# A change to a kernel

A Trainium2 kernel in Tile. Each change is traced through the code before it is run; then its result is given, and at the end why.

## The inputs

From the reference program:

~~~python
D_MODEL = 1024
BATCH = 1
SEQ = 512
DEPTH = 1
GRID_W = 64
CTX_LEN = 256
F_GROUP_W = 128
F_WIDTH = D_MODEL // 2
F_GROUPS = F_WIDTH // F_GROUP_W
D_INNER = (3 * D_MODEL) // 2
SSD_HEAD_DIM = 64
SSD_HEADS = D_INNER // SSD_HEAD_DIM
SSD_GROUPS = 4
D_STATE = 128
CONV_W = 3
CHUNK = 128
CONV_CH = D_INNER + 2 * SSD_GROUPS * D_STATE
N_BRANCH = 2
P_IN = F_WIDTH + D_INNER + CONV_CH + 2 * SSD_HEADS + N_BRANCH * D_MODEL
N_EXPERTS = 16
EC_FACTOR = 2
EXPERT_FF = D_MODEL
N_MOD = 6
RMS_EPS = 1e-6
kernel_name = "hybrid_fnet_ssd_ec_moe_dit_block"
_drawn_inputs = setup_inputs
def setup_inputs(seed: int = 0) -> dict:
    key = jax.random.key(seed)
    ks = jax.random.split(key, 32)
    nrm = lambda k, shape, s: jax.random.normal(k, shape, jnp.float32) * s
    L = DEPTH
    dt0 = jnp.exp(jax.random.uniform(ks[12], (L, 2, SSD_HEADS), jnp.float32, np.log(1e-3), np.log(1e-1)))
    return {
        'x': nrm(ks[0], (BATCH, SEQ, D_MODEL), 1.0),
        'c': nrm(ks[1], (BATCH, D_MODEL), 1.0),
        'ctx': nrm(ks[2], (BATCH, CTX_LEN, D_MODEL), 1.0),
        'c_ctx': nrm(ks[3], (D_MODEL,), 1.0),
        'w_mod': nrm(ks[4], (L, D_MODEL, N_MOD * D_MODEL), 0.5 * D_MODEL ** -0.5),
        'b_mod': nrm(ks[5], (L, N_MOD * D_MODEL), 0.02),
        'norm_mix_pre': 1.0 + nrm(ks[6], (L, D_MODEL), 0.05),
        'norm_mix_post': 1.0 + nrm(ks[7], (L, D_MODEL), 0.05),
        'norm_ffn_pre': 1.0 + nrm(ks[8], (L, D_MODEL), 0.05),
        'norm_ffn_post': 1.0 + nrm(ks[9], (L, D_MODEL), 0.05),
        'w_in': nrm(ks[10], (L, D_MODEL, P_IN), D_MODEL ** -0.5),
        'conv_w': nrm(ks[11], (L, CONV_W, CONV_CH), CONV_W ** -0.5),
        'conv_b': nrm(ks[13], (L, CONV_CH), 0.02),
        'dt_bias': dt0 + jnp.log(-jnp.expm1(-dt0)),
        'a_log': jnp.log(jax.random.uniform(ks[14], (L, 2, SSD_HEADS), jnp.float32, 1.0, 16.0)),
        'd_skip': 1.0 + nrm(ks[15], (L, SSD_HEADS), 0.1),
        'ssd_norm': 1.0 + nrm(ks[16], (L, D_INNER), 0.05),
        'w_fourier': nrm(ks[17], (L, F_WIDTH, D_MODEL), F_WIDTH ** -0.5),
        'w_ssd_out': nrm(ks[18], (L, D_INNER, D_MODEL), D_INNER ** -0.5),
        'b_gate': nrm(ks[19], (L, N_BRANCH, D_MODEL), 0.1),
        'w_out': nrm(ks[20], (L, D_MODEL, D_MODEL), D_MODEL ** -0.5),
        'w_router': nrm(ks[21], (L, D_MODEL, N_EXPERTS), D_MODEL ** -0.5),
        'w_e_gate': nrm(ks[22], (L, N_EXPERTS, D_MODEL, EXPERT_FF), D_MODEL ** -0.5),
        'w_e_up': nrm(ks[23], (L, N_EXPERTS, D_MODEL, EXPERT_FF), D_MODEL ** -0.5),
        'w_e_down': nrm(ks[24], (L, N_EXPERTS, EXPERT_FF, D_MODEL), EXPERT_FF ** -0.5),
    }
def setup_inputs(seed=0):
    import zlib
    import numpy as np
    out = dict(_drawn_inputs(seed))
    spreads = {}
    factors = {'c_ctx': 2.756, 'norm_ffn_post': 3.822}
    for name, (base, spread) in spreads.items():
        noise = np.random.default_rng([zlib.crc32(name.encode()), seed]).standard_normal(out[name].shape)
        drawn = base * np.exp(spread * noise) if base else spread * noise
        out[name] = __import__('jax').numpy.asarray(drawn.astype(out[name].dtype))
    for name, factor in factors.items():
        out[name] = (out[name] * factor).astype(out[name].dtype)
    return out
~~~

## The kernel

This version passes the check below. Parts that the changes do not touch are left out, as marked.

~~~python
from contextlib import ExitStack
import numpy as np
import concourse.bass as bass
import concourse.tile as tile
from concourse import mybir
from concourse._compat import with_exitstack
F32 = mybir.dt.float32
F32R = mybir.dt.float32r
BF16 = mybir.dt.bfloat16
I32 = mybir.dt.int32
AF = mybir.ActivationFunctionType
ALU = mybir.AluOpType
AX = mybir.AxisListType
P = 128
T = 512
TC = 256
D = 1024
KT = 8
G = 4
HG = 6
NH = 24
NCH = 4
NE = 16
CAP = 64
EPS = 1e-6
NEG = -1e30
_COLS = {}
def _col_layout():
    off = 0
    for name, n in (("gain1", 8), ("bsh1", 8), ("bsc1", 8), ("bmod2", 32), ("post1", 8), ("pre2", 8),
                    ("post2", 8), ("cw0", 20), ("cw1", 20), ("cw2", 20), ("cb", 20), ("ssdn", 12),
                    ("bgate", 16), ("dskip", 12), ("cc", 16)):
        _COLS[name] = (off, n)
        off += n
    return off
_NCOL = _col_layout()
WARM = 36
CUTS = ((0, 1024, 2048), (0, 1024, 2048), (0, 1024, 2048), (0, 512, 1024, 1536, 2048))
WARM0 = (24, 4, 8)
PAT = ["sfsfsfsfsfsfsfss"] * 4
ND = 4 * 258 + 2 * P + 257
def _ap(ap, offset, dims):
    return bass.AP(tensor=ap.tensor, offset=ap.offset + offset, ap=dims)
@with_exitstack
def block_kernel(ctx: ExitStack, tc: tile.TileContext, a: dict, out: bass.AP):
    nc = tc.nc
    sync, act, dve, pool, pe = nc.sync, nc.scalar, nc.vector, nc.gpsimd, nc.tensor
    engines = {e.engine for e in (act, dve, pool, pe)}
    cp = ctx.enter_context(tc.tile_pool(name="const", bufs=1))
    sp = ctx.enter_context(tc.tile_pool(name="slab", bufs=1))
    tp = ctx.enter_context(tc.tile_pool(name="tmp", bufs=2))
    dp = ctx.enter_context(tc.tile_pool(name="dscr", bufs=1, space=bass.MemoryType.DRAM))
    pm = ctx.enter_context(tc.tile_pool(name="pmm", bufs=5, space=bass.MemoryType.PSUM))
    ps = ctx.enter_context(tc.tile_pool(name="psd", bufs=3, space=bass.MemoryType.PSUM))
    def S(name, slot):
        return sp.tile([P, 2048], F32, name=name, tag=f"S{slot}")
    def MM(name):
        return pm.tile([P, 512], F32, name=name, tag="mm")
    def SD(name):
        return ps.tile([P, 512], F32, name=name, tag="sd")
    def R(ap):
        return ap.bitcast(F32R)
    def v(t, off, *dims):
        n = int(np.prod(dims))
        s = t[:, off:off + n]
        if len(dims) == 2:
            return s.rearrange("p (a b) -> p a b", b=dims[1])
        if len(dims) == 3:
            return s.rearrange("p (a b c) -> p a b c", b=dims[1], c=dims[2])
        return s
    def in_order(first, engines=engines):
        ins = nc.cur_bb.bb.instructions
        k = next(k for k in reversed(range(len(ins))) if ins[k] is first)
        last = {}
        for i in ins[k:]:
            if i.engine in engines:
                if i.engine in last:
                    tc.add_manual_dep(i, last[i.engine].name,
                                      mybir.DependencyInfo(mybir.DependencyClass.NoSync, mybir.DependencyReason.DATA),
                                      reason="order")
                last[i.engine] = i
    def hold(begin, anchors):
        for i in nc.cur_bb.bb.instructions[begin:]:
            for a in anchors:
                if i.engine == a.engine:
                    tc.add_manual_dep(i, a.name, mybir.DependencyInfo(mybir.DependencyClass.NoSync, mybir.DependencyReason.DATA),
                                      reason="order")
    cols = cp.tile([P, _NCOL], F32, name="cols")
    def col(name, i=0, n=1):
        o, m = _COLS[name]
        return cols[:, o + i:o + i + n]
    xT = [S(f"xT{i}", i) for i in range(2)]
    for i in range(4):
        sync.dma_start(xT[i // 2][:, 1024 * (i % 2):1024 * (i % 2) + 1024], a["xT"][i // 2][:, 1024 * (i % 2):1024 * (i % 2) + 1024])
        if i == 0:
            sync.dma_start(cols, a["cols"])
    misc = S("misc", 20)
    rowc = misc[:, 1952:2048]
    wmod = []
    wav = []
    def load_wave(j):
        w = S(f"wmod{j}", 5 + j % 3)
        sync.dma_start(w, a["wmod1"][j])
        wmod.append(w)
        w = S(f"wav{j}", 21 + j % 2)[:, 0:640]
        sync.dma_start(w, a["w_wave"][j])
        wav.append(w)
    load_wave(0)
    cT = S("cT", 3)
    sync.dma_start(cT, a["ctxT"])
    sync.dma_start(rowc, a["rowc"])
    mats = cp.tile([P, 2 * P + 64], F32, name="mats")
    ones, ident = mats[:, 0:P], mats[:, P:2 * P]
    iota = mats[:, 2 * P:2 * P + 64]
    dts_ = S("dts", 19)
    U, L, SLs, SUs = [dts_[:, 1536 + P * i:1536 + P * i + P] for i in range(4)]
    pool.memset(ones, 1.0)
    for m, sgn, base, op in ((ident, 1, 0, ALU.is_equal), (U, 1, 0, ALU.is_ge), (L, -1, 0, ALU.is_ge),
                             (SLs, -1, -1, ALU.is_ge), (SUs, 1, -1, ALU.is_ge)):
        pool.affine_select(out=m, in_=ones, pattern=[[sgn, P]], compare_op=op, fill=0.0, base=base,
                           channel_multiplier=-sgn)
    pool.iota(iota, pattern=[[1, 64]], base=0, channel_multiplier=0, allow_small_or_imprecise_dtypes=True)
    Ub = cp.tile([P, P], BF16, name="Ub")
    onesb = cp.tile([P, P], BF16, name="onesb")
    zerob = cp.tile([P, P], BF16, name="zerob")
    pool.memset(zerob, 0.0)
    pool.tensor_copy(Ub, U)
    pool.tensor_copy(onesb, ones)
    sel = cp.tile([P, 2], F32, name="sel")
    dve.tensor_add(sel, ident[:, 0:2], ident[:, 32:34])
    dve.tensor_add(sel, sel, ident[:, 64:66])
    dve.tensor_add(sel, sel, ident[:, 96:98])
    act.activation(misc[:, 1280:1281], ones[:, 0:1], AF.Silu)
    cc = v(misc, 1024, 8, 32)
    pool.memset(cc, 0.0)
    act.activation(cc[:, :, 0:2], col("cc", 0, 16).rearrange("p (k e) -> p k e", e=2), AF.Silu)
    rs = S("rs", 18)
    rtok = cp.tile([P, 4, 6], F32, name="rtok")
    pss = MM("pss")
    prs = MM("prs")
    wc_ps = [SD(f"w0c_{i}") for i in range(2)]
    def rstd_tok(y, ssum, m, t, n):
        dve.tensor_scalar(m, ssum, 1.0 / n, EPS, op0=ALU.mult, op1=ALU.add)
        newton(y, m, t)
    def newton(y, m, t, between=()):
        fill = iter(between)
        def step(f, *args, **kw):
            f(*args, **kw)
            next(fill, lambda: None)()
        def myy():
            if y.shape[-1] == 1:
                step(dve.scalar_tensor_tensor, t, y, m, y, op0=ALU.mult, op1=ALU.mult)
            else:
                step(dve.tensor_mul, t, y, m)
                step(dve.tensor_mul, t, t, y)
        step(dve.tensor_scalar, y.bitcast(I32), m.bitcast(I32), -0.5, float(0x5F1FFFF9), op0=ALU.mult, op1=ALU.add)
        myy()
        step(dve.tensor_scalar, t, t, -0.703952253, 0.703952253 * 2.38924456, op0=ALU.mult, op1=ALU.add)
        step(dve.tensor_mul, y, y, t)
        myy()
        step(dve.tensor_scalar, m, t, 0.375, -1.25, op0=ALU.mult, op1=ALU.add)
        step(dve.tensor_mul, t, t, m)
        dve.scalar_tensor_tensor(y, t, 1.875, y, op0=ALU.add, op1=ALU.mult)
        for f in fill:
            f()
    def bcast_rows(dst, src, n):
        for c in range(n):
            pe.matmul(dst[:, 128 * c:128 * c + 128], lhsT=src[:, c:c + 1].to_broadcast([P, P]), rhs=ident,
                      start=True, stop=True)
    zero = rs[:, 1536:1792].bitcast(BF16)
    pool.memset(rs[:, 1536:1792], 0.0)
    def sum_squares(pss, src, slots, w):
        q = [S(f"sq{w}{i}", slots[i]) for i in range(len(src))]
        sq = [t[:, 1024 * k:1024 * k + 1024] for t in q for k in range(2)]
        n = len(sq) - 1
        for i, p in enumerate(sq):
            act.activation(p, src[i // 2][:, 1024 * (i % 2):1024 * (i % 2) + 1024], AF.Square)
            for h in range(512, w - 1, -256) if w == 256 else (512,):
                dve.tensor_add(p[:, 0:h], p[:, 0:h], p[:, h:2 * h])
            if 0 < i < n:
                dve.tensor_add(sq[0][:, 0:w], sq[0][:, 0:w], p[:, 0:w])
        for c in range(w // 128):
            for k in (0, n):
                pe.matmul(pss[:, c:c + 1], lhsT=sq[k][:, 128 * c:128 * c + 128], rhs=ones[:, 0:1], start=(k == 0), stop=(k == n))
    bsc1p = dts_[:, 1392:1400]
    dve.tensor_scalar_add(bsc1p, col("bsc1", 0, 8), 1.0)
    gps = SD("gps")
    modc = v(dts_, 1400, 8, 4)
    def gemv(j, between=()):
# ... lines 190 to 197 left out
        gsb = tp.tile([P, 256], F32, name=f"gsb{j}", tag="xw")
        act.copy(gsb, gps[:, 0:256])
        for s in range(2):
            pe.matmul(gps[:, 256 + 4 * j + 2 * s:258 + 4 * j + 2 * s], lhsT=gsb[:, 128 * s:128 * s + 128], rhs=sel,
                      start=True, stop=True)
        dve.tensor_scalar_add(modc[:, j, 0:2], gps[:, 256 + 4 * j:258 + 4 * j], col("bsh1", j))
        dve.tensor_scalar(modc[:, j, 2:4], gps[:, 258 + 4 * j:260 + 4 * j], bsc1p[:, j:j + 1], col("gain1", j),
                          op0=ALU.add, op1=ALU.mult)
    rsb = rs[:, 0:768]
    wl_ps = [MM(f"w0_{i}") for i in range(5)]
    def warm(dst, n):
        for _ in range(n):
            pe.matmul(dst, lhsT=zerob, rhs=zerob[:, None, :].to_broadcast([P, 4, P]), start=True, stop=True)
    def split(hi, lo, src):
        act.copy(hi, src)
        dve.tensor_sub(lo, src, hi.bitcast(F32))
    wavs = {}
    def wave_weights(j):
        wavs[j] = S(f"wavs{j}", (8, 9, 17)[j % 3])
        split(R(wavs[j][:, 0:640]), R(wavs[j][:, 640:1280]), wav[j])
    warm(wl_ps[4], 1)
    first = nc.cur_bb.bb.instructions[-1]
    warm(wl_ps[4], WARM0[0])
    sum_squares(pss, xT, (2, 4), 512)
    rstd_tok(rtok[:, 0, 0:4], pss[:, 0:4], rtok[:, 1, 0:4], rtok[:, 2, 0:4], D)
    wave_weights(0)
    gemv(0, (lambda: warm(wl_ps[4], WARM0[1]), lambda: bcast_rows(prs, rtok[:, 0, 0:4], 4),
             lambda: act.copy(rsb[:, 0:512], prs)))
    warm(wl_ps[4], WARM0[2])
    hhi = [S(f"hhi{i}", 10 + i) for i in range(2)]
    hlo = [S(f"hlo{i}", 12 + i) for i in range(2)]
    chi, clo = S("chi", 14), S("clo", 15)
    def HH(kt):
        return R(v(hhi[kt // 4], 512 * (kt % 4), 512))
    def HL(kt):
        return R(v(hlo[kt // 4], 512 * (kt % 4), 512))
    def CH(kt):
        return R(v(chi, 256 * kt, 256))
    def CL(kt):
        return R(v(clo, 256 * kt, 256))
    def make_h(j):
        xs = v(xT[j // 4], 512 * (j % 4), 512)
        dve.tensor_mul(xs, xs, rsb[:, 0:512])
        dve.tensor_scalar(xs, xs, modc[:, j, 2:3], modc[:, j, 0:1], op0=ALU.mult, op1=ALU.add)
        act.copy(HH(j), xs)
        dve.tensor_sub(HL(j), xs, HH(j).bitcast(F32))
    def make_c(j):
# ... lines 245 to 257 left out
        dve.tensor_sub(CL(j), cs, CH(j).bitcast(F32))
    def mm3(dst, wh, wl, kt, hi, lo, nk=KT, start=True, stop=True):
        pe.matmul(dst, lhsT=wh, rhs=hi, start=(kt == 0 and start), stop=False)
        pe.matmul(dst, lhsT=wh, rhs=lo, start=False, stop=False)
        pe.matmul(dst, lhsT=wl, rhs=hi, start=False, stop=(kt == nk - 1 and stop))
    def conv(psum, ct, dst, rows, width):
        with tc.high_priority():
            act.activation(dst, psum, AF.Identity, bias=col("cb", ct), scale=col("cw1", ct))
            d3 = dst.rearrange("p (r w) -> p r w", w=width)
            p3 = psum.rearrange("p (r w) -> p r w", w=width)
            dve.scalar_tensor_tensor(d3[:, :, 1:width], p3[:, :, 0:width - 1], col("cw0", ct), d3[:, :, 1:width],
                                     op0=ALU.mult, op1=ALU.add)
            dve.scalar_tensor_tensor(d3[:, :, 0:width - 1], p3[:, :, 1:width], col("cw2", ct), d3[:, :, 0:width - 1],
                                     op0=ALU.mult, op1=ALU.add)
            act.activation(dst, dst, AF.Silu)
    CT_OF = lambda g, i: g * 3 + i if i < 3 else (12 + g if i == 3 else 16 + g)
    raw = []
    def wtile(idx, slot=None):
        if not raw:
            raw.append(S("raw", 7))
        w = raw[0][:, 1024 * (idx % 2):1024 * (idx % 2) + 1024]
        sync.dma_start(w, a["w_rest"][idx])
        hl = S(f"whl{idx}", (9, 18)[idx % 2] if slot is None else slot)
        with tc.high_priority():
            split(R(hl[:, 0:1024]), R(hl[:, 1024:2048]), w)
        return R(hl[:, 0:1024]), R(hl[:, 1024:2048])
    def proj_tile(idx, lat, ctxp=None):
        whi, wlo = wtile(idx)
        for kt in range(KT):
            wh = whi[:, 128 * kt:128 * kt + 128]
            wl = wlo[:, 128 * kt:128 * kt + 128]
            mm3(lat, wh, wl, kt, HH(kt), HL(kt))
            if ctxp is not None:
                mm3(ctxp, wh, wl, kt, CH(kt), CL(kt))
    A = [S("A0", 16)]
    wc = [wc_ps[i // 2][:, 256 * (i % 2):256 * (i % 2) + 256] for i in range(4)]
    def wave_ctx(j):
        make_c(j)
        for i in range(4):
            wh, wl = R(wavs[j][:, 128 * i:128 + 128 * i]), R(wavs[j][:, 640 + 128 * i:768 + 128 * i])
            mm3(wc[i], wh, wl, j, CH(j), CL(j), start=False, stop=(i % 2 == 1))
# ... lines 299 to 318 left out
    B = [S("B0", 17)]
    def conv_group(g, i, lat, ctxp):
        dst = A[g][:, 512 * i:512 * i + 512] if i < 4 else B[g][:, 0:512]
        conv(lat, CT_OF(g, i), dst, 8, 64)
        for k in range(len(ctxp)):
            j = i + 1 - len(ctxp) + k
            conv(ctxp[k], CT_OF(g, j), B[g][:, 512 + 256 * j:768 + 256 * j], 1, 256)
# ... lines 326 to 335 left out
    for p, hi, lo, n in ((pdt, HH, HL, 512), (pdc, CH, CL, 256)):
        for kt in range(KT):
# ... lines 338 to 340 left out
    with tc.high_priority():
# ... lines 342 to 362 left out
        NT = 6
# ... lines 364 to 379 left out
        for k, (m, lo) in enumerate(((U, 0), (L, 24), (SLs, 0), (SUs, 24))):
# ... lines 381 to 390 left out
        pk = v(pt, 192, 2, 48)
# ... lines 392 to 405 left out
        rowd = dp.tile([2, 96, 128], F32, name="rowd")
        sync.dma_start(rowd.rearrange("d c t -> c d t"), rowsb.rearrange("c (d t) -> c d t", d=2))
    def run(work):
        for _ in work:
            pass
    def ssd(g):
        X = A[g]
# ... lines 413 to 425 left out
        H = lambda d, c: Hs[d][:, 384 * c:384 * c + 384]
        def weighted(w, c, name):
            t = tp.tile([P, 384], F32, name=name, tag="xw")
            dve.tensor_tensor(t.rearrange("p (h q) -> p h q", h=HG),
                              tok(c)[:, 0:384].rearrange("p (h q) -> p h q", h=HG),
                              w[:, :, None].to_broadcast([P, HG, 64]), op=ALU.mult)
            return t
# ... lines 433 to 453 left out
        cb = tp.tile([P, 512], F32, name=f"cb{g}", tag="cb")
# ... lines 455 to 479 left out
        def products(c, parts):
            py = SD(f"py{g}{c}")
            for b, (mk, rb) in enumerate(parts):
                for hb in range(3):
                    h = 3 * b + hb
                    i, j = divmod(h, 2)
                    for k, (l, r) in enumerate(((tok(c), mk), (H(0, c), rb[:, 0]), (H(1, c), rb[:, 1]))):
                        pe.matmul(py[64 * j:64 * j + 64, 128 * i:128 * i + 128], lhsT=l[:, 64 * h:64 * h + 64], rhs=r[:, hb],
                                  start=(k == 0), stop=(k == 2))
            yv = X[:, 0:1536].rearrange("p (i t) -> p i t", i=3)[:, :, 128 * c:128 * c + 128]
            dve.tensor_add(yv, yv, v(py, 0, 3, 128))
# ... lines 491 to 500 left out
    def zgate(g, base):
        for i in range(3):
            p = MM(f"z{g}{i}")
            proj_tile(base + i, p)
            sz = tp.tile([P, 512], F32, name=f"sz{g}{i}", tag="sz")
# ... lines 506 to 508 left out
            sq = tp.tile([P, 512], F32, name=f"sq{g}{i}", tag="sz")
# ... lines 510 to 531 left out
    mod2 = cp.tile([P, 32], F32, name="mod2")
    def mod_cols(ps_):
        for p in ps_:
            w = S(f"wm2_{p}", 21 + p % 2)
            sync.dma_start(w, a["wmod2"][p])
            for s in range(2):
                wv = w[:, 1024 * s:1024 * s + 1024]
                dve.scalar_tensor_tensor(wv, wv, 1.0, crow, op0=ALU.mult, op1=ALU.mult,
                                         accum_out=mod2[:, 2 * p + s:2 * p + s + 1])
    uT = S("uT", 14)
    u3 = v(uT, 0, 4, 512)
    def fourier_in():
        for i in range(4):
            p = MM(f"uf{i}")
            proj_tile(24 + i, p)
            act.copy(u3[:, i], p)
            yield
    def weave(pattern, main, fill):
        for ch in pattern:
            next(main if ch == "s" else fill, None)
        run(main)
        run(fill)
    fills = {}
    def chained(*works):
        for w in works:
            yield from w
# ... lines 558 to 583 left out
    v256 = tp.tile([1, 512], F32, name="v256", tag="sz")
    act.copy(v256, p[0:1, :])
    fh, fl = S("fh", 14), S("fl", 15)
    for g in range(4):
# ... lines 588 to 595 left out
        ta = tp.tile([P, 257], F32, name=f"ta{g}", tag="xw")
        act.copy(ta, pa[:, 0:257])
        ft = tp.tile([P, 512], F32, name=f"ft{g}", tag="cb")
# ... lines 599 to 603 left out
    def gate(idx, j, ba, dst):
        p = MM(f"gt{idx}")
        proj_tile(idx, p)
        act.activation(dst, p, AF.Sigmoid, bias=col("bgate", 8 * ba + j))
# ... lines 608 to 617 left out
    rsty = tp.tile([P, 512], F32, name="rsty", tag="cb")
# ... lines 619 to 627 left out
    SH2, G2 = mod2[:, 8:16], mod2[:, 16:24]
    pmr = SD("pmr")
    pe.transpose(pmr[0:32, 0:128], mod2, ident)
    mrow = tp.tile([32, 128], F32, name="mrow", tag="sz")
    act.copy(mrow, pmr[0:32, 0:128])
    modd = dp.tile([32, 128], F32, name="modd")
# ... lines 634 to 639 left out
    sel16 = cp.tile([P, NE], F32, name="sel16")
# ... lines 641 to 644 left out
    for kt in range(KT):
        pe.matmul(plb[:, 0:NE], lhsT=SH2[:, kt:kt + 1].to_broadcast([P, P]), rhs=wr[:, kt, 0:NE], start=(kt == 0), stop=(kt == KT - 1))
    lb = cp.tile([P, NE], F32, name="lb")
# ... lines 648 to 653 left out
        for kt in range(4):
# ... lines 655 to 662 left out
        act.activation(yv(yh, k), y, AF.Copy, scale=col("ssdn", k))
        dve.scalar_tensor_tensor(yv(yl, k), y, col("ssdn", k), yv(yh, k).bitcast(F32), op0=ALU.mult, op1=ALU.subtract)
    mh, ml = [S("mh0", 16), None], [S("ml0", 0), None]
    h2 = [None, None]
    tv = lambda t, c: t[c // 2][:, 1024 * (c % 2):1024 * (c % 2) + 1024]
    mix0 = [MM(f"mix0{c}") for c in range(NCH)]
    wo0, wo1 = {}, {}
    def mix_step(dst, w, c, kt):
        l, l2 = R(mv(mh, kt)[:, 128 * c:128 * c + 128]), R(mv(ml, kt)[:, 128 * c:128 * c + 128])
        rh, rl = [t[:, 512 * (kt % 2):512 * (kt % 2) + 512] for t in w[kt // 2]]
        pe.matmul(dst, lhsT=l, rhs=rh, start=(kt == 0), stop=False)
        pe.matmul(dst, lhsT=l, rhs=rl, start=False, stop=False)
        pe.matmul(dst, lhsT=l2, rhs=rh, start=False, stop=(kt == KT - 1))
    nxt = [51]
    def next_unit(slot=None):
        nxt[0] += 1
        return wtile(nxt[0] - 1, slot)
# ... lines 680 to 685 left out
        for kt in range(12):
# ... lines 687 to 702 left out
    for kt in (6, 7):
# ... lines 704 to 708 left out
    h2 = [S("h20", 17), S("h21", 19)]
    st = cp.tile([P, 4, 2], F32, name="st")
    affs = cp.tile([P, 2, 2, 32], F32, name="affs")
# ... lines 712 to 714 left out
    ssq = cp.tile([P, 5, 2, 2], F32, name="ssq")
    rsd = cp.tile([P, 5, 2], F32, name="rsd")
    rtmp = cp.tile([P, 2, 2], F32, name="rtmp")
    work, mix1 = {}, {}
    def half(c, n, p):
        junk = tp.tile([P, 512], F32, name=f"jm{c}{n}", tag="sz")
        act.activation(junk, p, AF.Square, scale=D ** -0.5, accum_out=ssq[:, c, 0, n:n + 1])
        h = tv(h2, c)[:, 512 * n:512 * n + 512]
        if n == 0:
            dve.tensor_mul(h, p, G1[:, 0:512])
        else:
            act.copy(h, p)
            pool.tensor_mul(h, h, G1[:, 512:1024])
    def rsqrt(step, lo, hi, between=()):
        y, m, t = rsd[:, step, lo:hi], rtmp[:, 0, lo:hi], rtmp[:, 1, lo:hi]
        dve.scalar_tensor_tensor(m, ssq[:, step, lo:hi, 0], EPS, ssq[:, step, lo:hi, 1], op0=ALU.add, op1=ALU.add)
        newton(y, m, t, between)
    def residual(c):
        x, h = tv(hx, c), tv(h2, c)
        if not work:
            wk = S("wk", 7)
            work.update({i: wk[:, 1024 * (i % 2):1024 * (i % 2) + 1024] for i in range(NCH)})
        for n in range(2):
            sl = slice(512 * n, 512 * n + 512)
            dve.scalar_tensor_tensor(x[:, sl], h[:, sl], rsd[:, c, 0:1], x[:, sl], op0=ALU.mult, op1=ALU.add)
            junk = tp.tile([P, 512], F32, name=f"jx{c}{n}", tag="sz")
            act.activation(junk, x[:, sl], AF.Square, scale=D ** -0.5, accum_out=ssq[:, c + 1, 1, n:n + 1])
    def transposed(c):
        for n in range(2):
            p = SD(f"hTp{c}{n}")
            for k in range(4):
                o = 512 * n + 128 * k
                pe.transpose(p[:, 128 * k:128 * k + 128], tv(hx, c)[:, o:o + 128], ident)
            o = work[c][:, 512 * n:512 * n + 512]
            if n == 0 and c == NCH - 1:
                dve.tensor_copy(o, p)
            else:
                act.copy(o, p)
    lg = {}
    def logits(c):
        lg[c] = MM(f"lg{c}")
        for n in range(2):
            for g in range(4):
                kt = 4 * n + g
                pe.matmul(lg[c][32 * g:32 * g + 32, 0:128], lhsT=wr[:, kt], rhs=work[c][:, 128 * kt:128 * kt + 128],
                          start=(n == 0), stop=(n == 1))
    def summed(c):
        lp = tp.tile([P, 128], F32, name=f"lp{c}", tag="sz")
        act.copy(lp, lg[c][:, 0:128])
        pe.matmul(lg[c][:, 128:128 + NE], lhsT=lp, rhs=sel16, start=True, stop=True)
    def softmax(c):
        def negmax_exp():
            dve.tensor_reduce(st[:, c, 0:1], aff[c], axis=AX.X, op=ALU.max, negate=True)
            act.activation(aff[c], aff[c], AF.Exp, bias=st[:, c, 0:1], accum_out=st[:, c, 1:2])
        return (lambda: dve.scalar_tensor_tensor(aff[c], lg[c][:, 128:128 + NE], rsd[:, c + 1, 1:2], lb, op0=ALU.mult,
                                                 op1=ALU.add),
                negmax_exp,
                lambda: dve.reciprocal(st[:, c, 1:2], st[:, c, 1:2]),
                lambda: dve.tensor_scalar_mul(aff[c], aff[c], st[:, c, 1:2]))
    def by_expert(c):
        k = c % 2
        pe.transpose(lg[c][0:48, 256:384], affs[:, k].rearrange("p h e -> p (h e)")[:, 0:48], ident)
        act.copy(tk[:, 128 * k:128 * k + 128], lg[c][0:48, 256:384])
    def second_norm(c):
        act.activation(tv(h2, c), tv(hx, c), AF.Copy, scale=rsd[:, c + 1, 1:2])
    def second_half(c, lo=0, hi=KT):
        if lo == 0:
            mix1[c] = MM(f"mix1{c}")
        for kt in range(lo, hi):
            mix_step(mix1[c], wo1, c, kt)
    tk = tp.tile([48, 256], F32, name="tk", tag="cb")
    best = tp.tile([48, 65], F32, name="best", tag="xw")
    pool.memset(best[:, 0:1], 2.0)
    for c in range(NCH):
        half(c, 0, mix0[c])
    first = tc.nc.cur_bb.bb.instructions[-1]
    second_half(0)
    half(0, 1, mix1[0])
# ... lines 793 to 815 left out
    transposed(2)
    wp = MM("wp")
    warm(wp, 3)
    summed(1)
# ... lines 820 to 828 left out
    f1[1]()
    nop = lambda: None
    rsqrt(4, 1, 2, (nop, f2[0], f2[1], f1[2], f1[3]))
    logits(3)
# ... lines 833 to 851 left out
    b2 = tp.tile([NE, 2, 65], F32, name="b2", tag="sz")
    dve.tensor_copy(b2[:, 0], best[32:48])
    dve.tensor_tensor(b2[:, 1], best[0:NE], b2[:, 0, 64::-1], op=ALU.min)
    thr = cp.tile([NE, 1], F32, name="thr")
    dve.tensor_reduce(thr, b2[:, 1], axis=AX.X, op=ALU.max)
    dg = cp.tile([NE, NE], F32, name="dg")
    dve.tensor_scalar_mul(dg, ident[0:NE, 0:NE], thr)
    pv = SD("pv")
    pe.matmul(pv[:, 0:NE], lhsT=ones[0:NE, :], rhs=dg, start=True, stop=True)
    first = nc.cur_bb.bb.instructions[-1]
    ge = cp.tile([P, 4, 2, NE], BF16, name="ge")
    gv = ge.rearrange("p (h k) s e -> p h k s e", k=2)
    vb = pv[:, None, None, 0:NE].to_broadcast([P, 2, 2, NE])
    dve.tensor_tensor(gv[:, :, :, 0], affv, vb, op=ALU.is_gt)
    dve.tensor_tensor(gv[:, :, :, 1], affv, vb, op=ALU.is_equal)
    ppos = SD("ppos")
    pe.matmul(ppos[:, 0:128], lhsT=zerob, rhs=zerob, start=True, stop=False)
    for c in range(NCH):
        for k in range(c + 1):
            pe.matmul(ppos[:, 32 * c:32 * c + 32], lhsT=Ub if k == c else onesb, rhs=ge[:, k].rearrange("p a e -> p (a e)"),
                      start=False, stop=False)
    for k in range(NCH):
        pe.matmul(v(ppos, 0, 4, 2, NE)[:, :, 1], lhsT=onesb, rhs=ge[:, k, 0][:, None, :].to_broadcast([P, 4, NE]),
                  start=False, stop=(k == NCH - 1))
    warm(wp, 6)
    in_order(first, {pe.engine})
    slot = cp.tile([P, 4, NE], F32, name="slot")
    sl2 = tp.tile([P, 4, 2, NE], F32, name="sl2", tag="sz")
    dve.tensor_tensor(sl2, v(ppos, 0, 4, 2, NE), ge, op=ALU.mult)
    dve.scalar_tensor_tensor(slot, sl2[:, :, 0], -1.0, sl2[:, :, 1], op0=ALU.add, op1=ALU.add)
    acc = None
    wnames = ("w_eg", "w_eu", "w_ed")
    FIRST = (21, 22, 23, 8, 10, 11, 12, 13, 14, 16, 0, 3, 9, 4, 6, 5, 1, 2, 20, 21, 22, 8, 23)
    RING = (10, 11, 12, 13, 14, 16, 0, 3, 4, 1, 2, 20, 21, 22, 23)
    ring = [0]
    def ring_tile(name):
        i = ring[0]
        ring[0] += 1
        return S(name, FIRST[i] if i < len(FIRST) else RING[(i - len(FIRST)) % len(RING)])
    def weights(kind, q):
        tiles = {}
        for k in range(4):
            if kind == "w_eu" and q == NE // 2 - 1 and k == 2:
                G3.append(ring_tile("g3")[:, 0:1024])
                for n in range(2):
                    p = SD(f"g3{n}")
                    bcast_rows(p, mod2[:, 24 + 4 * n:28 + 4 * n], 4)
                    act.copy(G3[0][:, 512 * n:512 * n + 512], p)
            for e in range(2):
                tiles[k, e] = ring_tile(f"{kind}{q}{k}{e}")
            cuts = CUTS[k] if kind == "w_ed" and q == NE // 2 - 1 else (0, 2048)
            for lo, hi in zip(cuts, cuts[1:]):
                for e in range(2):
                    sync.dma_start(tiles[k, e][:, lo:hi], a[kind][2 * q + e, k][:, lo:hi])
        return tiles
    G3 = []
    def expert_mm(w, lhs, pout, ks=(0, 1, 2, 3)):
        for k in ks:
            for i in range(2):
                kt = 2 * k + i
                for n in range(2):
                    for e in range(2):
                        pe.matmul(pout[n][64 * e:64 * e + 64, :], lhsT=lhs(kt)[:, 64 * e:64 * e + 64],
                                  rhs=w[k, e][:, 1024 * i + 512 * n:1024 * i + 512 * n + 512],
                                  start=(kt == 0), stop=(kt == KT - 1))
    fst = cp.tile([P, 7, 4], F32, name="fst")
    def scatter(q, m, pd, pT, afs):
        yeh = tp.tile([P, 256], F32, name=f"yeh{q}{m}", tag="sz")
        yel = tp.tile([P, 256], F32, name=f"yel{q}{m}", tag="xw")
        act.activation(R(yeh), pd, AF.Copy, scale=afs)
        dve.scalar_tensor_tensor(R(yel), pd, afs, yeh, op0=ALU.mult, op1=ALU.subtract)
        for i in range(2):
            p = SD(f"sc{q}{m}{i}")
            pv = v(p, 0, 2, 256)
            for c in range(2):
                for k, y in enumerate((yeh, yel)):
                    pe.matmul(pv[:, c], lhsT=R(pT[:, 2 * i + c]), rhs=R(y), start=(k == 0), stop=(k == 1))
            av = v(acc[i], 0, 2, 1024)[:, :, 256 * m:256 * m + 256]
            if q == 0:
                dve.tensor_copy(av, pv)
            else:
                dve.tensor_add(av, av, pv)
            if q == NE // 2 - 1:
                for c in range(2):
                    junk = tp.tile([P, 256], F32, name=f"jk{m}{i}{c}", tag="sz")
                    sq = fst[:, m, 2 * i + c:2 * i + c + 1]
                    if m == 3 and i == 1:
                        dve.scalar_tensor_tensor(junk, av[:, c], 1.0 / D, av[:, c], op0=ALU.mult, op1=ALU.mult, accum_out=sq)
                    else:
                        act.activation(junk, av[:, c], AF.Square, scale=D ** -0.5, accum_out=sq)
                pool.tensor_tensor(av, av, G3[0][:, None, 256 * m:256 * m + 256].to_broadcast([P, 2, 256]), op=ALU.mult)
    for q in range(NE // 2):
        pk_ = S(f"pk{q}", 7 + q % 2)
        xe = v(pk_, 0, 8, 128)
        pm_ = v(pk_, 1024, 4, 128)
        pT = tp.tile([P, 4, 128], F32, name=f"pTs{q}", tag="cb")
        dve.tensor_tensor(pm_.rearrange("p c (e s) -> p c e s", e=2), iota[:, None, None, :].to_broadcast([P, 4, 2, 64]),
                          slot[:, :, 2 * q:2 * q + 2][:, :, :, None].to_broadcast([P, 4, 2, 64]), op=ALU.is_equal)
        wg = weights("w_eg", q)
        pg = [MM(f"pg{q}{n}") for n in range(2)]
        for k in range(4):
            for kt in (2 * k, 2 * k + 1):
                p = SD(f"xe{q}{kt}")
                for c in range(NCH):
                    pe.matmul(p[:, 0:128], lhsT=tv(h2, c)[:, 128 * kt:128 * kt + 128], rhs=pm_[:, c], start=(c == 0),
                              stop=(c == NCH - 1))
                act.activation(xe[:, kt], p[:, 0:128], AF.Identity, bias=SH2[:, kt:kt + 1], scale=G2[:, kt:kt + 1])
            expert_mm(wg, lambda kt: xe[:, kt], pg, (k,))
        p = SD(f"pT{q}")
        for c in range(NCH):
            pe.transpose(p[:, 128 * c:128 * c + 128], pm_[:, c], ident)
        act.copy(R(pT), v(p, 0, 4, 128))
        p = SD(f"as{q}")
        for c in range(NCH):
            pe.matmul(p[:, 0:NE], lhsT=pm_[:, c], rhs=aff[c], start=(c == 0), stop=(c == NCH - 1))
        afs = tp.tile([P, 1], F32, name=f"afs{q}", tag="afs")
        for e in range(2):
            act.copy(afs[64 * e:64 * e + 64], p[64 * e:64 * e + 64, 2 * q + e:2 * q + e + 1])
        wu = weights("w_eu", q)
        pu = [MM(f"pu{q}{n}") for n in range(2)]
        expert_mm(wu, lambda kt: xe[:, kt], pu)
        hh = S(f"hid{q}", 9)
        hid, hidT = hh[:, 0:1024], v(hh, 1024, 8, 128)
        for n in range(2):
            hv = hid[:, 512 * n:512 * n + 512]
            act.activation(hv, pg[n], AF.Silu)
            dve.tensor_mul(hv, hv, pu[n])
            p = SD(f"ht{q}{n}")
            for k in range(4):
                pe.transpose(p[:, 128 * k:128 * k + 128], hv[:, 128 * k:128 * k + 128], ident)
            act.copy(hidT[:, 4 * n:4 * n + 4], v(p, 0, 4, 128))
        wd = weights("w_ed", q)
        pd = []
        if q == 0:
            acc = [S("acc0", 6), S("acc1", 5)]
        for n in range(2):
            for m in (2 * n, 2 * n + 1):
                o = 256 * (m % 2)
                if m % 2 == 0 or q == NE // 2 - 1:
                    pd.append(MM(f"pd{q}{m}"))
                for kt in range(KT):
                    for e in range(2):
                        pe.matmul(pd[-1][64 * e:64 * e + 64, o:o + 256], lhsT=hidT[:, kt, 64 * e:64 * e + 64],
                                  rhs=wd[m, e][:, 256 * kt:256 * kt + 256], start=(kt == 0), stop=(kt == KT - 1))
                scatter(q, m, pd[-1][:, o:o + 256], pT, afs)
    for m in (1, 2):
        dve.tensor_add(fst[:, 0], fst[:, 0], fst[:, m])
    dve.scalar_tensor_tensor(fst[:, 4], fst[:, 3], EPS, fst[:, 0], op0=ALU.add, op1=ALU.add)
    newton(fst[:, 5], fst[:, 4], fst[:, 6])
    for c, cuts in ((0, (0, 512, 1024)), (1, (0, 1024)), (3, (0, 512, 1024)), (2, (0, 1024))):
        for lo, hi in zip(cuts, cuts[1:]):
            x, y, r = tv(hx, c)[:, lo:hi], tv(acc, c)[:, lo:hi], fst[:, 5, c:c + 1]
            if c == 3:
                act.activation(y, y, AF.Copy, scale=r)
                pool.tensor_add(x, x, y)
            else:
                dve.scalar_tensor_tensor(x, y, r, x, op0=ALU.mult, op1=ALU.add)
            sync.dma_start(out[128 * c:128 * c + 128, lo:hi], x)
def _dft():
    r = np.arange(P)
    p = np.arange(256).reshape(2, P).T
    k = np.arange(257)
    ang = 2 * np.pi / 512 * ((p[:, :, None] * k) % 512)
    m = 2 * np.pi / P * ((r[:, None] * r[None, :]) % P)
    pad = lambda t: np.pad(t, ((0, 0), (0, 0), (0, 1))).reshape(P, -1)
    alt = np.zeros((P, 257))
    alt[0] = 1.0 - 2.0 * (k % 2)
    dft = np.concatenate([pad(np.cos(ang)), pad(np.sin(ang)), np.cos(m) / 256, np.sin(m) / 256, alt], 1)
    return dft.astype(np.float32)
def _layout(x, c, ctx, c_ctx, w_mod, b_mod, norm_mix_pre, norm_mix_post, norm_ffn_pre, norm_ffn_post,
            w_in, conv_w, conv_b, dt_bias, a_log, d_skip, ssd_norm, w_fourier, w_ssd_out, b_gate, w_out,
            w_router, w_e_gate, w_e_up, w_e_down):
    n = lambda t: np.asarray(t, dtype=np.float32)
    pk = lambda t: n(t).reshape(-1, P).T
    A = {}
    bm = n(b_mod)[0].reshape(6, D)
    parts = {"gain1": pk(norm_mix_pre), "bsh1": pk(bm[0]), "bsc1": pk(bm[1]), "bmod2": pk(bm[2:]),
             "post1": pk(norm_mix_post), "pre2": pk(norm_ffn_pre), "post2": pk(norm_ffn_post),
             "cw0": pk(n(conv_w)[0, 0]), "cw1": pk(n(conv_w)[0, 1]), "cw2": pk(n(conv_w)[0, 2]), "cb": pk(conv_b),
             "ssdn": pk(ssd_norm), "bgate": pk(b_gate), "dskip": pk(np.repeat(n(d_skip)[0], 64)),
             "cc": np.stack([pk(c), pk(c_ctx)], 2).reshape(P, 16)}
    A["cols"] = np.concatenate([parts[k] for k in _COLS], 1)
    A["dft"] = _dft()
    A["xT"] = n(x)[0].T.reshape(2, 4, P, T).transpose(0, 2, 1, 3).reshape(2, P, 2048)
    A["ctxT"] = n(ctx)[0].T.reshape(KT, P, TC).transpose(1, 0, 2).reshape(P, 2048)
    A["rowc"] = np.concatenate([np.broadcast_to(n(t)[0].reshape(1, 48), (P, 48)) for t in (dt_bias, a_log)], 1)
    wm = n(w_mod)[0].reshape(KT, P, 6, 8, P)
    A["wmod1"] = wm[:, :, 0:2].transpose(3, 1, 0, 2, 4).reshape(8, P, 2048)
    wi = n(w_in)[0]
    ct = lambda off, i: wi[:, off + P * i:off + P * i + P]
    xs, bt, cm, z, uf, gt = (lambda i: ct(2048, i)), (lambda i: ct(3584, i)), (lambda i: ct(4096, i)), \
        (lambda i: ct(512, i)), (lambda i: ct(0, i)), (lambda i: ct(4656, i))
    w0 = np.concatenate([xs(0), xs(1), xs(2), bt(0), cm(0)], 1)
    A["w_wave"] = w0.reshape(KT, P, 640)
    A["w_dt"] = wi[:, 4608:4656].reshape(KT, P, 48).transpose(1, 0, 2).reshape(P, 384)
    tiles = []
    for g in range(1, G):
        tiles += [xs(3 * g + i) for i in range(3)] + [bt(g), cm(g)] + [z(3 * g - 3 + i) for i in range(3)]
    tiles += [uf(i) for i in range(4)] + [z(9 + i) for i in range(3)] + [gt(8 + i) for i in range(8)] + [gt(i) for i in range(8)]
    units = [np.stack(tiles).reshape(47, KT, P, P).transpose(0, 2, 1, 3).reshape(47, P, D)]
    for w in (w_fourier, w_ssd_out):
        w = n(w)[0].reshape(-1, P, 8, P).transpose(2, 0, 1, 3).reshape(-1, 8, P, P)
        units.append(w.transpose(0, 2, 1, 3).reshape(-1, P, D))
    wo = n(w_out)[0].reshape(4, 2, P, 2, 512).transpose(3, 0, 2, 1, 4).reshape(2, 4, P, D)
    units[-1] = np.insert(units[-1], (3, 6, 9, 12), wo[0], axis=0)
    units.append(wo[1])
    A["w_rest"] = np.concatenate(units)
    A["crow"] = n(c).reshape(1, D)
    wt = n(w_mod)[0][:, 2 * D:].T.reshape(16, 2, P, D)
    A["wmod2"] = wt.transpose(0, 2, 1, 3).reshape(16, P, 2048)
    A["xtok"] = n(x)[0].reshape(2, 2, P, D).transpose(0, 2, 1, 3).reshape(2, P, 2048)
    A["w_rout"] = n(w_router)[0].reshape(KT, P, NE).transpose(1, 0, 2).reshape(P, 128)
    for k, w in (("w_eg", w_e_gate), ("w_eu", w_e_up), ("w_ed", w_e_down)):
        t = n(w)[0].reshape(NE, KT, P, 4, 256)
        t = t.transpose((0, 2, 3, 1, 4) if k == "w_ed" else (0, 2, 1, 3, 4))
        A[k] = t.reshape(NE, P, 4, 2048).transpose(0, 2, 1, 3)
    return {k: np.ascontiguousarray(t, dtype=np.float32) for k, t in A.items()}
def kernel(**inputs):
# ... lines 1070 to 1074 left out
    for name, a in _layout(**inputs).items():
        arrays[f"in_{name}_dram"] = a
        args[name] = nc.dram_tensor(f"in_{name}_dram", a.shape, mybir.dt.from_np(a.dtype), kind="ExternalInput").ap()
    out = nc.dram_tensor("out_0_dram", (T, D), F32, kind="ExternalOutput").ap()
# ... lines 1079 to 1083 left out
~~~

## The check

Each version is built for the chip and then run in the instruction-level simulator with its race detector on. The run must end, and the outputs must be finite and agree with the reference within bounds. A version can fail by a data race, a semaphore race, a deadlock, NaN or inf, wrong values, a read of memory that it has not written, or a refusal by the build. The simulator fills memory that was never written with NaN and refuses most reads of bytes that still belong to an earlier tile. Tile gives a tile its slot at its first write; tiles of one tag take their slots in the order in which the code first writes them, while other ready work may be reordered; a deadlock over slots is found when the kernel is built.

## Change 1, to the kernel above

~~~diff
--- before.py
+++ after.py
@@ -74,6 +74,15 @@
         last = {}
         for i in ins[k:]:
             if i.engine in engines:
+                if i.engine in last:
+                    tc.add_manual_dep(i, last[i.engine].name,
+                                      mybir.DependencyInfo(mybir.DependencyClass.NoSync, mybir.DependencyReason.DATA),
+                                      reason="order")
+                last[i.engine] = i
+    def hold_order(begin, engines_):
+        last = {}
+        for i in nc.cur_bb.bb.instructions[begin:]:
+            if i.engine in engines_:
                 if i.engine in last:
                     tc.add_manual_dep(i, last[i.engine].name,
                                       mybir.DependencyInfo(mybir.DependencyClass.NoSync, mybir.DependencyReason.DATA),
@@ -879,10 +888,10 @@
     sl2 = tp.tile([P, 4, 2, NE], F32, name="sl2", tag="sz")
     dve.tensor_tensor(sl2, v(ppos, 0, 4, 2, NE), ge, op=ALU.mult)
     dve.scalar_tensor_tensor(slot, sl2[:, :, 0], -1.0, sl2[:, :, 1], op0=ALU.add, op1=ALU.add)
-    acc = None
-    wnames = ("w_eg", "w_eu", "w_ed")
-    FIRST = (21, 22, 23, 8, 10, 11, 12, 13, 14, 16, 0, 3, 9, 4, 6, 5, 1, 2, 20, 21, 22, 8, 23)
-    RING = (10, 11, 12, 13, 14, 16, 0, 3, 4, 1, 2, 20, 21, 22, 23)
+    NP = NE // 2
+    acc = []
+    FIRST = (21, 22, 23, 8, 10, 11, 12, 13, 14, 16, 0, 3, 9, 4, 6, 5, 1, 2, 20, 21, 22, 23, 10, 11)
+    RING = (12, 13, 14, 16, 0, 3, 9, 4, 1, 2, 20, 21, 22, 23, 10, 11)
     ring = [0]
     def ring_tile(name):
         i = ring[0]
@@ -891,109 +900,138 @@
     def weights(kind, q):
         tiles = {}
         for k in range(4):
-            if kind == "w_eu" and q == NE // 2 - 1 and k == 2:
-                G3.append(ring_tile("g3")[:, 0:1024])
-                for n in range(2):
-                    p = SD(f"g3{n}")
-                    bcast_rows(p, mod2[:, 24 + 4 * n:28 + 4 * n], 4)
-                    act.copy(G3[0][:, 512 * n:512 * n + 512], p)
             for e in range(2):
                 tiles[k, e] = ring_tile(f"{kind}{q}{k}{e}")
-            cuts = CUTS[k] if kind == "w_ed" and q == NE // 2 - 1 else (0, 2048)
+            cuts = CUTS[k] if kind == "w_ed" and q == NP - 1 else (0, 2048)
             for lo, hi in zip(cuts, cuts[1:]):
                 for e in range(2):
                     sync.dma_start(tiles[k, e][:, lo:hi], a[kind][2 * q + e, k][:, lo:hi])
         return tiles
-    G3 = []
-    def expert_mm(w, lhs, pout, ks=(0, 1, 2, 3)):
-        for k in ks:
-            for i in range(2):
-                kt = 2 * k + i
-                for n in range(2):
-                    for e in range(2):
-                        pe.matmul(pout[n][64 * e:64 * e + 64, :], lhsT=lhs(kt)[:, 64 * e:64 * e + 64],
-                                  rhs=w[k, e][:, 1024 * i + 512 * n:1024 * i + 512 * n + 512],
-                                  start=(kt == 0), stop=(kt == KT - 1))
+    def expert_mm(w, xe, pout):
+        for kt in range(KT):
+            for n in range(2):
+                for e in range(2):
+                    o = 1024 * (kt % 2) + 512 * n
+                    pe.matmul(pout[n][64 * e:64 * e + 64, :], lhsT=xe[:, kt, 64 * e:64 * e + 64],
+                              rhs=w[kt // 2, e][:, o:o + 512], start=(kt == 0), stop=(kt == KT - 1))
     fst = cp.tile([P, 7, 4], F32, name="fst")
-    def scatter(q, m, pd, pT, afs):
-        yeh = tp.tile([P, 256], F32, name=f"yeh{q}{m}", tag="sz")
-        yel = tp.tile([P, 256], F32, name=f"yel{q}{m}", tag="xw")
-        act.activation(R(yeh), pd, AF.Copy, scale=afs)
-        dve.scalar_tensor_tensor(R(yel), pd, afs, yeh, op0=ALU.mult, op1=ALU.subtract)
-        for i in range(2):
-            p = SD(f"sc{q}{m}{i}")
-            pv = v(p, 0, 2, 256)
-            for c in range(2):
-                for k, y in enumerate((yeh, yel)):
-                    pe.matmul(pv[:, c], lhsT=R(pT[:, 2 * i + c]), rhs=R(y), start=(k == 0), stop=(k == 1))
-            av = v(acc[i], 0, 2, 1024)[:, :, 256 * m:256 * m + 256]
-            if q == 0:
-                dve.tensor_copy(av, pv)
-            else:
-                dve.tensor_add(av, av, pv)
-            if q == NE // 2 - 1:
-                for c in range(2):
-                    junk = tp.tile([P, 256], F32, name=f"jk{m}{i}{c}", tag="sz")
-                    sq = fst[:, m, 2 * i + c:2 * i + c + 1]
-                    if m == 3 and i == 1:
-                        dve.scalar_tensor_tensor(junk, av[:, c], 1.0 / D, av[:, c], op0=ALU.mult, op1=ALU.mult, accum_out=sq)
-                    else:
-                        act.activation(junk, av[:, c], AF.Square, scale=D ** -0.5, accum_out=sq)
-                pool.tensor_tensor(av, av, G3[0][:, None, 256 * m:256 * m + 256].to_broadcast([P, 2, 256]), op=ALU.mult)
-    for q in range(NE // 2):
-        pk_ = S(f"pk{q}", 7 + q % 2)
-        xe = v(pk_, 0, 8, 128)
-        pm_ = v(pk_, 1024, 4, 128)
-        pT = tp.tile([P, 4, 128], F32, name=f"pTs{q}", tag="cb")
+    def gather(q):
+        pk_ = S(f"pk{q}", 7)
+        xe, pm_ = v(pk_, 0, 8, 128), v(pk_, 1024, 4, 128)
         dve.tensor_tensor(pm_.rearrange("p c (e s) -> p c e s", e=2), iota[:, None, None, :].to_broadcast([P, 4, 2, 64]),
                           slot[:, :, 2 * q:2 * q + 2][:, :, :, None].to_broadcast([P, 4, 2, 64]), op=ALU.is_equal)
+        picked[q] = (xe, pm_)
+        for kt in range(KT):
+            if kt % 4 == 0:
+                p = v(SD(f"xe{q}{kt}"), 0, 4, 128)
+            for c in range(NCH):
+                pe.matmul(p[:, kt % 4], lhsT=tv(h2, c)[:, 128 * kt:128 * kt + 128], rhs=pm_[:, c], start=(c == 0),
+                          stop=(c == NCH - 1))
+            if kt % 4 == 3:
+                for k in range(kt - 3, kt + 1):
+                    act.activation(xe[:, k], p[:, k % 4], AF.Identity, bias=SH2[:, k:k + 1], scale=G2[:, k:k + 1])
+            yield
+    def scatter(q, ys, pT):
+        for n in range(2):
+            for c in range(NCH):
+                p = SD(f"sc{q}{n}{c}")
+                for k in range(2):
+                    o = 1024 * k + 512 * n
+                    pe.matmul(p, lhsT=R(pT[c // 2][:, 128 * (c % 2):128 * (c % 2) + 128]), rhs=R(ys[:, o:o + 512]),
+                              start=(k == 0), stop=(k == 1))
+                av = tv(acc, c)[:, 512 * n:512 * n + 512]
+                if q == 0:
+                    dve.tensor_copy(av, p)
+                else:
+                    dve.tensor_add(av, av, p)
+                yield
+    def scatter_last(m, ys, pT):
+        for i in range(2):
+            p = v(SD(f"sl{m}{i}"), 0, 2, 256)
+            for c in range(2):
+                for k in range(2):
+                    o = 1024 * k + 256 * m
+                    pe.matmul(p[:, c], lhsT=R(pT[i][:, 128 * c:128 * c + 128]), rhs=R(ys[:, o:o + 256]), start=(k == 0),
+                              stop=(k == 1))
+            av = v(acc[i], 0, 2, 1024)[:, :, 256 * m:256 * m + 256]
+            dve.tensor_add(av, av, p)
+            for c in range(2):
+                junk = tp.tile([P, 256], F32, name=f"jk{m}{i}{c}", tag="sz")
+                sq = fst[:, m, 2 * i + c:2 * i + c + 1]
+                if m == 3 and i == 1:
+                    dve.scalar_tensor_tensor(junk, av[:, c], 1.0 / D, av[:, c], op0=ALU.mult, op1=ALU.mult, accum_out=sq)
+                else:
+                    act.activation(junk, av[:, c], AF.Square, scale=D ** -0.5, accum_out=sq)
+            pool.tensor_tensor(av, av, G3[:, None, 256 * m:256 * m + 256].to_broadcast([P, 2, 256]), op=ALU.mult)
+    def scaled(ys, lo, hi, pd, afs):
+        yh_, yl_ = ys[:, lo:hi], ys[:, 1024 + lo:1024 + hi]
+        act.activation(R(yh_), pd, AF.Copy, scale=afs)
+        dve.scalar_tensor_tensor(R(yl_), pd, afs, yh_, op0=ALU.mult, op1=ALU.subtract)
+    picked = {}
+    begin_experts = len(nc.cur_bb.bb.instructions)
+    run(gather(0))
+    for q in range(NP):
+        last = q == NP - 1
+        xe, pm_ = picked.pop(q)
         wg = weights("w_eg", q)
         pg = [MM(f"pg{q}{n}") for n in range(2)]
-        for k in range(4):
-            for kt in (2 * k, 2 * k + 1):
-                p = SD(f"xe{q}{kt}")
-                for c in range(NCH):
-                    pe.matmul(p[:, 0:128], lhsT=tv(h2, c)[:, 128 * kt:128 * kt + 128], rhs=pm_[:, c], start=(c == 0),
-                              stop=(c == NCH - 1))
-                act.activation(xe[:, kt], p[:, 0:128], AF.Identity, bias=SH2[:, kt:kt + 1], scale=G2[:, kt:kt + 1])
-            expert_mm(wg, lambda kt: xe[:, kt], pg, (k,))
-        p = SD(f"pT{q}")
-        for c in range(NCH):
-            pe.transpose(p[:, 128 * c:128 * c + 128], pm_[:, c], ident)
-        act.copy(R(pT), v(p, 0, 4, 128))
+        expert_mm(wg, xe, pg)
+        if last:
+            G3 = ring_tile("g3")[:, 0:1024]
+            for n in range(2):
+                p = SD(f"g3{n}")
+                bcast_rows(p, mod2[:, 24 + 4 * n:28 + 4 * n], 4)
+                act.copy(G3[:, 512 * n:512 * n + 512], p)
+        hid = [tp.tile([P, 512], F32, name=f"hid{q}{n}", tag="sz") for n in range(2)]
+        for n in range(2):
+            act.activation(hid[n], pg[n], AF.Silu)
+        wu = weights("w_eu", q)
+        pu = [MM(f"pu{q}{n}") for n in range(2)]
+        expert_mm(wu, xe, pu)
+        for n in range(2):
+            dve.tensor_mul(hid[n], hid[n], pu[n])
         p = SD(f"as{q}")
         for c in range(NCH):
             pe.matmul(p[:, 0:NE], lhsT=pm_[:, c], rhs=aff[c], start=(c == 0), stop=(c == NCH - 1))
         afs = tp.tile([P, 1], F32, name=f"afs{q}", tag="afs")
         for e in range(2):
             act.copy(afs[64 * e:64 * e + 64], p[64 * e:64 * e + 64, 2 * q + e:2 * q + e + 1])
-        wu = weights("w_eu", q)
-        pu = [MM(f"pu{q}{n}") for n in range(2)]
-        expert_mm(wu, lambda kt: xe[:, kt], pu)
-        hh = S(f"hid{q}", 9)
-        hid, hidT = hh[:, 0:1024], v(hh, 1024, 8, 128)
+        hidT = []
         for n in range(2):
-            hv = hid[:, 512 * n:512 * n + 512]
-            act.activation(hv, pg[n], AF.Silu)
-            dve.tensor_mul(hv, hv, pu[n])
             p = SD(f"ht{q}{n}")
             for k in range(4):
-                pe.transpose(p[:, 128 * k:128 * k + 128], hv[:, 128 * k:128 * k + 128], ident)
-            act.copy(hidT[:, 4 * n:4 * n + 4], v(p, 0, 4, 128))
+                pe.transpose(p[:, 128 * k:128 * k + 128], hid[n][:, 128 * k:128 * k + 128], ident)
+            hidT.append(v(tp.tile([P, 512], F32, name=f"hidT{q}{n}", tag="cb"), 0, 4, 128))
+            act.copy(hidT[n], v(p, 0, 4, 128))
+        p = SD(f"pT{q}")
+        for c in range(NCH):
+            pe.transpose(p[:, 128 * c:128 * c + 128], pm_[:, c], ident)
+        pT = [tp.tile([P, 256], F32, name=f"pTs{q}{i}", tag="xw") for i in range(2)]
+        for i in range(2):
+            act.copy(R(pT[i]), p[:, 256 * i:256 * i + 256])
         wd = weights("w_ed", q)
-        pd = []
         if q == 0:
             acc = [S("acc0", 6), S("acc1", 5)]
-        for n in range(2):
-            for m in (2 * n, 2 * n + 1):
-                o = 256 * (m % 2)
-                if m % 2 == 0 or q == NE // 2 - 1:
-                    pd.append(MM(f"pd{q}{m}"))
-                for kt in range(KT):
-                    for e in range(2):
-                        pe.matmul(pd[-1][64 * e:64 * e + 64, o:o + 256], lhsT=hidT[:, kt, 64 * e:64 * e + 64],
-                                  rhs=wd[m, e][:, 256 * kt:256 * kt + 256], start=(kt == 0), stop=(kt == KT - 1))
-                scatter(q, m, pd[-1][:, o:o + 256], pT, afs)
+        ys = S(f"ys{q}", 8)
+        for m in range(4):
+            o = 256 * (m % 2)
+            if m % 2 == 0 or last:
+                pd = MM(f"pd{q}{m}")
+            for kt in range(KT):
+                for e in range(2):
+                    pe.matmul(pd[64 * e:64 * e + 64, o:o + 256], lhsT=hidT[kt // 4][:, kt % 4, 64 * e:64 * e + 64],
+                              rhs=wd[m, e][:, 256 * kt:256 * kt + 256], start=(kt == 0), stop=(kt == KT - 1))
+            if last:
+                scaled(ys, 256 * m, 256 * m + 256, pd[:, o:o + 256], afs)
+                if m > 0:
+                    scatter_last(m - 1, ys, pT)
+            elif m % 2 == 1:
+                scaled(ys, 256 * m - 256, 256 * m + 256, pd, afs)
+        if last:
+            scatter_last(3, ys, pT)
+        else:
+            weave("fsfsfsfsfsfsfsfs", scatter(q, ys, pT), gather(q + 1))
+    hold_order(begin_experts, {pe.engine})
     for m in (1, 2):
         dve.tensor_add(fst[:, 0], fst[:, 0], fst[:, m])
     dve.scalar_tensor_tensor(fst[:, 4], fst[:, 3], EPS, fst[:, 0], op0=ALU.add, op1=ALU.add)
~~~

### Trace

1. Hunks in order.
 - `hold_order(begin, engines_)` is new: it chains instructions of the named engines from an instruction index on. It is called once, with `{pe.engine}`, after the expert loop.
 - `FIRST` and `RING` are rewritten. Slot 8 leaves the end of FIRST, and slot 9 enters RING.
 - The `g3` tile moves from inside `weights("w_eu", 7)` at k == 2 to just after `expert_mm(wg, xe, pg)` of the last trip.
 - `expert_mm` is reindexed.
 - `gather` is a generator on slab slot 7 and `sd` banks.
 - `scatter` and `scatter_last` replace the old scatter. They use tag `sd`, `acc` in slots 6 and 5, and `fst`.
 - `scaled` writes `ys` in slot 8.
 - `hid` goes to tag `sz`, `hidT` to `cb`, and `pT` to `xw`, two tiles each.
 - `weave` interleaves scatter(q) with gather(q+1).

2. `hold_order`: it walks in trace order and gives each PE instruction a NoSync edge to the previous PE instruction. Trace order agrees with data flow on PE, since no consumer is traced before its producer. The chain itself makes no cycle. It does fix the order of slot demands, so PSUM and slab slots need checking against it.

3. `sd` tag, three buffers, during the weave "fsfs…". Trips: f allocates `xe{q+1}0` and writes columns 0:128; s allocates sc00; f writes columns 128:256; s allocates sc01; f writes 256:384; s allocates sc02; f writes 384:512 and then four activations read the bank. Could sc02 need the bank that `xe` holds? `xe` holds one bank. sc00 is freed by its DVE copy or add, which depends on nothing later on PE. Slots come from a free pool, so sc02 takes the bank of sc00. This closes.

4. Accumulation groups in one bank.
 - In gather, the group of `p[:, kt % 4]` runs c = 0..3 to completion before the next group's `start`. The Trainium skill's PSUM page says the first matmul clears bits over the bank and quadrants but not the data, so finished columns stay.
 - In `pd`, the e = 0 and e = 1 groups are open together, but on partitions 0-63 and 64-127, which are different quadrants. Columns o = 0 finish before o = 256 starts.
 - In `scatter_last`, c = 0 ends before c = 1 starts.
 No sums are lost.

5. Indices. For m = 1, `scaled(ys, 0, 512, pd, afs)`; for m = 3, `scaled(ys, 512, 1024, ...)`. Scatter reads `1024 * k + 512 * n`, so k = 0 gives the high part and k = 1 the low part. `pT[c // 2][:, 128 * (c % 2)...]` is the transpose of `pm_[:, c]`. `tv(acc, c)` and `v(acc[i], 0, 2, 1024)` address the same bytes. `hidT[kt // 4][:, kt % 4, ...]` matches the old hidT[kt]. Values agree.

6. Slot 7: does `pk{q+1}` overwrite `pk{q}` too early? Its first write is the `is_equal` in gather(q+1), traced after the last reads of `pk{q}`: `expert_mm(wu, xe, pu)`, the `as` matmuls, and the `pT` transposes. It waits on those only. Closed. `picked[q]` is set on the generator's first step, before `picked.pop(q)`.

7. Tags with two buffers. `hid` pair in `sz`: last read by the `ht` transposes; the next `sz` tiles are `jk` or the next `hid`, all later. `hidT` pair in `cb`: last read by the m = 3 matmuls. `pT` pair in `xw`: read by scatter before the next trip's pair. In the last trip `jk` starts after the transposes. No hold across a needed allocation.

8. Slab ring, first trip. FIRST has 24 entries: eg0 takes 21,22,23,8,10,11,12,13; eu0 takes 14,16,0,3,9,4,6,5; ed0 takes 1,2,20,21,22,23,10,11. `acc0` in 6 and `acc1` in 5 follow eu0, whose matmuls precede scatter. `ys0` in 8 follows eg0. Each closes on PE order.

9. Middle trip, q = 3: ring indices 72..95, so RING positions (72-24) % 16 = 0 onwards. Each tile's earlier holder is the tile 16 indices before. eg3's first tile at index 72 follows index 56, which is 56 - 48 = 8, eu2 k = 0. That one is read by eu2 matmuls, earlier on PE. Closed: a weight tile always follows one consumed earlier.

10. Last trip, q = 7, with the long-lived tile in the ring. Indices before it: 7·24 = 168. eg7 takes 168..175. Then `G3 = ring_tile("g3")[:, 0:1024]` takes index 176, RING position (176-24) % 16 = 152 % 16 = 8, slot 1. eu7 takes 177..184 and ed7 takes 185..192. RING has 16 entries: 12,13,14,16,0,3,9,4,1,2,20,21,22,23,10,11. Index 192 gives (192-24) % 16 = 168 % 16 = 8, slot 1 again. Index 192 is the eighth ed7 tile, `tiles[3, 1]`.

11. Is `g3` released before `w_ed7` tile (3,1) is filled? The slab pool has `bufs=1`, so slot 1 holds one tile. G3's last readers are `pool.tensor_tensor(av, av, G3[:, None, 256 * m:...]...)` in `scatter_last(3, ys, pT)`. That call reads `ys[:, o:o + 256]` with m = 3, written by `scaled(ys, 768, 1024, pd[:, o:o + 256], afs)`. That needs `pd73`, accumulated with `rhs=wd[m, e]` for m = 3, e = 1, which is the tile (3,1) itself. So the DMA into (3,1) waits for G3's release, G3's release waits for `scatter_last(3)`, and that waits for the DMA. This is a cycle on every schedule.

12. Check of the count against the passing code: there FIRST had 23 entries, RING 15, and g3 stood at 168 + 8 + 4 = 180, position 157 % 15 = 7. The next tile at that position would be index 195, past the last index 192. The old lengths left G3 alone; the new position and length meet exactly at the last tile. Recount of new FIRST: six groups of four, 24. Total tiles 8·24 + 1 = 193, so last index 192 stands.

13. Could the earlier readers or a different slot avoid it? `S(name, slot)` fixes the tag `S1`, and the tags do not share slots. The half-slice `[:, 0:1024]` does not shrink the tile.

14. Remaining operands: `act.copy(R(pT[i]), ...)`, `R(ys...)` written through R by both engines, Pool touching only `av` and G3 in SBUF; all legal.

15. Weighing: the slot cycle in step 11 is certain and would be met when the kernel is built, before any values exist. Nothing else found fails. Forecast: a deadlock over slab slot 1 between `g3` and the last `w_ed` tile.

Verdict before the run: it deadlocks (chance of passing: 3 in 100).

### Result

The version deadlocked.

~~~text
DeadlockException: Deadlock detected!
Tile w_ed731_7550 (needed by I-7552, InstDMACopy from kernel.py::908) is waiting for a slot of tag 'S1' of pool 'slab' (bufs=1); all of that tag's slots are held by g3_7431.
If the tiles on a line above must be live at the same time, raise bufs= for their tag or give some of them another tag.
  line 1117, in kernel: with _tile.TileContext(nc) as tc:
~~~

## Trying a fix

Step 11 found it: `w_ed731` (tile (3,1), index 192) waits for tag `S1`, held by `g3` from index 176, exactly 16 entries earlier. The repair must give `g3` an index whose next RING turn lies past the last draw.

~~~diff
--- before.py
+++ after.py
@@ -977,4 +977,5 @@
         pg = [MM(f"pg{q}{n}") for n in range(2)]
         expert_mm(wg, xe, pg)
+        wu = weights("w_eu", q)
         if last:
             G3 = ring_tile("g3")[:, 0:1024]
@@ -986,5 +987,4 @@
         for n in range(2):
             act.activation(hid[n], pg[n], AF.Silu)
-        wu = weights("w_eu", q)
         pu = [MM(f"pu{q}{n}") for n in range(2)]
         expert_mm(wu, xe, pu)
~~~

With `wu` drawn first, eu7 takes 176 to 183 and `g3` takes 184, slot 12, next due at 200, past 192. Slot 12 last held eg7's first tile, consumed by `expert_mm(wg, xe, pg)`. `w_ed731` now follows eu7's first tile in slot 1, consumed by `expert_mm(wu, xe, pu)`. Slab space and tile counts are unchanged. The risk is a fault that the build's stop hid, in the new weave or the scatter; none appears in the code. Chance of passing: 88 in 100.

The patched version passed the check.

The run confirms that drawing `wu` before `G3` removes the slot cycle; the patched version was not run on a chip. The patch cures the fault and takes nothing out of the change. The other hunks passed together, and no run tested one alone. "The repair must give `g3` an index" is too strong: a tile outside the ring would also do, if the left-out lines leave space.

## Why change 1 failed

By the check's rules and the message, a tag with one buffer serves one tile at a time, and the next tile waits for every use of the one before. A wait is safe while none of those uses depends on the waiting tile. Before the change, the place of the draw together with the list lengths protected `g3`: drawn at index 180 in a ring of 15, its slot came round next at 195, past the last draw at 192. Drawn at 176, it would have met index 191, `w_ed730`, under the old lengths too, and `pd73` also reads that tile; under the new lengths it met 192.

On a chip. The build stops while the instructions are being ordered, so no program exists and nothing reaches a chip.

The trace in hindsight. The forecast was right, by the reported cause. Steps 10 and 11 decided it, and both hold on a recount, as do the older figures in step 12. The sentence in step 12 that the old lengths left G3 alone is false as a reason: they did so with the draw at 180, not with the draw at 176, and the new lengths would also have been safe at 180, with the next turn at 196. The "always" of step 9 does not reach index 192, whose earlier holder is `g3`. The deciding lines are all printed. The patched version's pass settles that the rest of the change, such as the `hold_order` chain and the two-buffer `sz`, `cb` and `xw` tiles, passes the check together with the patch; the failing build itself shows nothing there beyond the cycle.

To carry over. When a ring of single-buffer slots is re-lengthened, or a long-lived tile moves within it, recount which later tile lands on that tile's slot, and check that no use of the long-lived tile depends on that later tile.
